# A change to a kernel

A Trainium2 kernel in Tile for eight cores. Each change is traced through the code before it is run; then its result is given, and at the end why.

## The inputs

From the reference program:

~~~python
D_MODEL = 1024
BATCH = 1
SEQ = 512
DEPTH = 1
MEM_LEN = 256
D_MIX = D_MODEL
D_DIFF = D_MIX // 2
D_HGRN = D_MIX // 4
D_XMEM = D_MIX // 4
H_DIFF = 4
DH_DIFF = D_DIFF // (2 * H_DIFF)
H_HGRN = 4
DK_HGRN = D_HGRN // H_HGRN
H_XMEM = 4
DH_XMEM = D_XMEM // H_XMEM
D_IN_PROJ = 3 * D_DIFF + 5 * D_HGRN + D_XMEM
Q_BLOCK = 128
HGRN_CHUNK = 16
N_EXPERTS = 32
TOP_K = 4
D_EXPERT = D_MODEL
SWIGLU_ALPHA = 1.702
SWIGLU_LIMIT = 7.0
MOE_BLOCK = 256
NORM_EPS = 1e-5
kernel_name = "hybrid_diffattn_hgrn2_memxattn_moe_encoder"
_first_inputs = setup_float32
_narrow_inputs = setup_float32
~~~

The reference program's inputs, by name, type and shape, before any split over the cores:

~~~text
x: bfloat16 [1, 512, 1024]
mem: bfloat16 [1, 256, 1024]
w_in: bfloat16 [1, 1024, 3072]
lam_q1: bfloat16 [1, 64]
lam_k1: bfloat16 [1, 64]
lam_q2: bfloat16 [1, 64]
lam_k2: bfloat16 [1, 64]
diff_norm_w: bfloat16 [1, 128]
hgrn_lb_fwd: bfloat16 [2, 256]
hgrn_lb_bwd: bfloat16 [2, 256]
hgrn_norm_w: bfloat16 [1, 256]
w_mem_kv: bfloat16 [1, 1024, 512]
w_o: bfloat16 [1, 1024, 1024]
ln1_g: bfloat16 [1, 1024]
ln1_b: bfloat16 [1, 1024]
router_w: bfloat16 [1, 1024, 32]
router_b: bfloat16 [1, 32]
w_gate_up: bfloat16 [1, 32, 1024, 2048]
b_gate_up: bfloat16 [1, 32, 2048]
w_down: bfloat16 [1, 32, 1024, 1024]
b_down: bfloat16 [1, 32, 1024]
ln2_g: bfloat16 [1, 1024]
ln2_b: bfloat16 [1, 1024]
~~~

## The kernel

This version passes the check below. Parts that the changes do not touch are left out, as marked.

~~~python
from concourse import mybir, bass
BF = mybir.dt.bfloat16
F32 = mybir.dt.float32
I32 = mybir.dt.int32
AF = mybir.ActivationFunctionType
ALU = mybir.AluOpType
AX = mybir.AxisListType
GROUPS = [list(range(8))]
ALPHA = 2.0 ** 0.25
EPS = 1e-5
CAP = 128
def input_shard_spec():
    e = ("core_a", "core_b", "hbm")
    return {
        "w_gate_up": (None, e, None, None),
        "b_gate_up": (None, e, None),
        "w_down": (None, e, None, None),
    }
def dbg(nc, name, ap):
    pass
def kernel(tc, ins, outs):
    nc = tc.nc
    V, S, P, T = nc.vector, nc.scalar, nc.gpsimd, nc.tensor
# ... lines 24 to 30 left out
    SYNC = lambda: mybir.DependencyInfo(mybir.DependencyClass.Sync, mybir.DependencyReason.DATA)
    NOSYNC = lambda: mybir.DependencyInfo(mybir.DependencyClass.NoSync, mybir.DependencyReason.DATA)
    paced = []
    def wload(dst, src, after=None, depth=4):
        d = nc.sync.dma_start(out=dst, in_=src)
        if len(paced) >= depth:
            tc.add_manual_dep(d.ins, paced[-depth].ins.name, SYNC(), reason="pace")
        if paced:
            tc.add_manual_dep(d.ins, paced[-1].ins.name, NOSYNC(), reason="order")
        if after is not None:
            tc.add_manual_dep(d.ins, after.ins.name, SYNC(), reason="gate")
        paced.append(d)
    wgu_d, wdn_d = ins["w_gate_up"][0], ins["w_down"][0]
    def load_gu(e, t):
        return [(t[:, k, :], wgu_d[e, k * 128:(k + 1) * 128, :]) for k in range(8)]
    def load_dn(e, t):
        return [(t[:, k:k + 2, :], wdn_d[e, k * 128:(k + 2) * 128, :].rearrange("(k p) n -> p k n", p=128)) for k in range(0, 8, 2)]
    queue = []
    NPRE, NMID = 7, 5
    def feed(n, after=None):
        for _ in range(n):
            wload(*queue.pop(0), after=after)
            after = None
    used = {}
    def exchange(c, dst, src, **pattern):
        i = used.get(id(c), 0)
        used[id(c)] = i + 1
        inc = c.remote_dma_broadcast_einops(dst, src, remote_sem=c.sems[i], **pattern)
        c.wait_inc(c.sems[i], inc, acquire=[dst])
    from contextlib import ExitStack
    with ExitStack() as es:
# ... lines 62 to 64 left out
        def ps(shape=(128, 512), dt=F32):
            return pp.tile(list(shape), dt, tag="b", name="b")
        ident = cst.tile([128, 128], BF, name="ident")
        identf = cst.tile([128, 128], F32, name="identf")
        hm = cst.tile([128, 512], F32, name="hm")
        gt = cst.tile([32, 128], BF, name="gt")
        bdn = cst.tile([32, 1024], BF, name="bdn")
        l2g = cst.tile([128, 512], BF, name="l2g")
        l2b = cst.tile([128, 512], BF, name="l2b")
        pavg = cst.tile([128, 128], F32, name="pavg")
        epsc = cst.tile([128, 1], F32, name="epsc")
        wguA = wp0.tile([128, 8, 2048], BF, name="wguA", tag="wguA")
        wdn0 = wp0.tile([128, 8, 1024], BF, name="wdn0", tag="wdnA")
        wgu1 = wp0.tile([128, 8, 2048], BF, name="wgu1")
# ... lines 79 to 81 left out
        for i in range(4):
            t = mp.tile([128, 1024], BF, name=f"x{i}", tag="ld", bufs=4)
            nc.sync.dma_start(out=t[:], in_=x[bass.ds(half * (384 - 256 * i) + i * 128, 128), :])
            xs.append(t)
        WC = 128 * 3 + 64 * 6
        wsb = mp.tile([128, 8, WC], BF, name="wsb")
# ... lines 88 to 95 left out
        ms = [mp.tile([128, 1024], BF, name=f"mem{i}") for i in range(2)]
        wkv = mp.tile([128, 8, 128], BF, name="wkv")
        wkv_d = ins["w_mem_kv"][0].rearrange("(k p) n -> p k n", p=128)
        def wpiece(c, n, off, q_):
            (nc.scalar if q_ else nc.sync).dma_start(out=wsb[:, :, c:c + n], in_=w3[:, :, bass.ds(off, n)])
        for pc in pieces[:4]:
# ... lines 102 to 109 left out
        tmpf = mp.tile([128, 128], F32, name="tmpf")
        P.iota(tmpf[:, 0:128], pattern=[[1, 128]], base=0, channel_multiplier=-1, allow_small_or_imprecise_dtypes=True)
        V.tensor_single_scalar(identf[:], tmpf[:, 0:128], 0.0, op=ALU.is_equal)
        jsel = mp.tile([128, 2, 128], BF, name="jsel")
        V.tensor_copy(ident[:], identf[:])
        V.tensor_copy(jsel[:, 0, :], identf[:])
        it2 = mp.tile([128, 128], F32, name="it2")
        P.iota(it2[:], pattern=[[1, 128]], base=-127, channel_multiplier=1, allow_small_or_imprecise_dtypes=True)
        V.tensor_single_scalar(jsel[:, 1, :], it2[:], 0.0, op=ALU.is_equal)
        J = mp.tile([128, 128], BF, name="J")
        V.tensor_copy(J[:], jsel[:, bass.ds(half, 1), :].rearrange("p a b -> p (a b)"))
        lbA, lbB = ins["hgrn_lb_fwd"], ins["hgrn_lb_bwd"]
        lb2 = mp.tile([128, 2, 2], BF, name="lb2")
        for d, src in ((0, lbA), (1, lbB)):
# ... lines 124 to 127 left out
        pa2 = mp.tile([128, 128], F32, name="pa2")
# ... lines 129 to 132 left out
        slt = mp.tile([128, 4], F32, name="slt")
        for i in range(4):
            V.memset(slt[:, i:i + 1], -(2.0 ** (-2.0 * (i + 1))))
        nsl = mp.tile([128, 1], F32, name="nsl")
        V.tensor_copy(nsl[:], slt[:, bass.ds(h, 1)])
        bias = mp.tile([128, 640], F32, name="bias")
        P.iota(bias[:], pattern=[[-1, 640]], base=128, channel_multiplier=1, allow_small_or_imprecise_dtypes=True)
        V.scalar_tensor_tensor(out=bias[:], in0=bias[:], scalar=-1.0, in1=bias[:], op0=ALU.mult, op1=ALU.max)
        V.tensor_scalar(bias[:], bias[:], nsl[:], None, ALU.mult)
        pi = mp.tile([128, 1], I32, name="pi")
        P.iota(pi[:], pattern=[[0, 1]], base=0, channel_multiplier=1)
        masks = [mp.tile([128, 4, 128], BF, name=f"mask{d}") for d in range(2)]
        sbf = mp.tile([128, 1], F32, name="sbf")
        sbi = mp.tile([128, 1], I32, name="sbi")
        odd = mp.tile([128, 1], F32, name="odd")
        tg = mp.tile([128, 2], F32, name="tg")
        tb4 = mp.tile([128, 4, 128], BF, name="tb4")
        for lv, B in enumerate((16, 16, 32, 64)):
            if lv:
                P.iota(tb4[:, lv, :], pattern=[[1, 128 // B], [0, B]], base=0, channel_multiplier=0, allow_small_or_imprecise_dtypes=True)
        same = mp.tile([128, 128], F32, name="same")
        for lv, (B, sh) in enumerate(((16, 4), (16, 4), (32, 5), (64, 6))):
            V.tensor_single_scalar(sbi[:], pi[:], sh, op=ALU.arith_shift_right)
            V.tensor_copy(sbf[:], sbi[:])
            if lv == 0:
                V.tensor_scalar(same[:], tb4[:, 1, :], sbf[:], None, ALU.is_equal)
                V.scalar_tensor_tensor(out=masks[0][:, 0, :], in0=tmpf[:, 0:128], scalar=0.0, in1=same[:], op0=ALU.is_ge, op1=ALU.mult)
                V.scalar_tensor_tensor(out=masks[1][:, 0, :], in0=tmpf[:, 0:128], scalar=0.0, in1=same[:], op0=ALU.is_le, op1=ALU.mult)
            else:
                V.tensor_single_scalar(sbi[:], sbi[:], 1, op=ALU.bitwise_and)
                V.tensor_copy(odd[:], sbi[:])
                V.scalar_tensor_tensor(out=tg[:, 0:1], in0=odd[:], scalar=-1000.0, in1=sbf[:], op0=ALU.mult, op1=ALU.add)
                V.tensor_scalar_add(tg[:, 0:1], tg[:, 0:1], 1.0)
                V.scalar_tensor_tensor(out=tg[:, 1:2], in0=odd[:], scalar=1000.0, in1=sbf[:], op0=ALU.mult, op1=ALU.add)
                V.tensor_scalar_add(tg[:, 1:2], tg[:, 1:2], -1001.0)
                for d in range(2):
                    V.tensor_scalar(masks[d][:, lv, :], tb4[:, lv, :], tg[:, d:d + 1], None, ALU.is_equal)
        lams = mp.tile([128, 4, 64], BF, name="lams")
        for i, nm in enumerate(("lam_q1", "lam_k1", "lam_q2", "lam_k2")):
            P.dma_start(out=lams[:, i, :], in_=ins[nm][0].partition_broadcast(128))
        wcol = mp.tile([128, 2], BF, name="wcol")
        V.memset(wcol[:], 1.0)
        P.dma_start(out=wcol[:, 0:1], in_=ins["diff_norm_w"][0].rearrange("(p o) -> p o", o=1))
        P.dma_start(out=wcol[0:64, 1:2], in_=ins["hgrn_norm_w"][0, bass.ds(h * 64, 64)].rearrange("(p o) -> p o", o=1))
        wo = wp0.tile([128, 4, 2, 1024], BF, name="wo", tag="wdnB")
        wo_d = ins["w_o"][0]
        xr = mp.tile([128, 512], BF, name="xr")
        l1g = mp.tile([128, 512], BF, name="l1g")
        l1b = mp.tile([128, 512], BF, name="l1b")
        rw = mp.tile([128, 8, 32], BF, name="rw")
        rb = mp.tile([128, 32], BF, name="rb")
        def owner_loads():
            wload(wo[:, 0:2, 0, :], wo_d[0:256].rearrange("(h p) n -> p h n", p=128))
            wload(wo[:, 2:4, 0, :], wo_d[256:512].rearrange("(h p) n -> p h n", p=128))
            wload(wo[0:64, :, 1, :], wo_d[512:768].rearrange("(h p) n -> p h n", p=64))
            wload(wo[64:128, :, 1, :], wo_d[768:1024].rearrange("(h p) n -> p h n", p=64))
        def param_loads(after):
            class G:
                def dma_start(self, **kw):
                    d = P.dma_start(**kw)
                    tc.add_manual_dep(d.ins, after.ins.name, NOSYNC(), reason="order")
            P_ = G()
            for n in range(2):
                P_.dma_start(out=xr[n * 64:n * 64 + 32, :], in_=x[bass.ds(pid * 32, 32), n * 512:(n + 1) * 512])
                P_.dma_start(out=xr[n * 64 + 32:n * 64 + 64, :], in_=x[bass.ds(256 + pid * 32, 32), n * 512:(n + 1) * 512])
                for (t, nm) in ((l1g, "ln1_g"), (l1b, "ln1_b"), (l2g, "ln2_g"), (l2b, "ln2_b")):
                    P_.dma_start(out=t[n * 64:(n + 1) * 64, :], in_=ins[nm][0, n * 512:(n + 1) * 512].partition_broadcast(64))
            P_.dma_start(out=rw[:], in_=ins["router_w"][0].rearrange("(k p) n -> p k n", p=128))
            P_.dma_start(out=rb[:], in_=ins["router_b"][0].partition_broadcast(128))
            P_.dma_start(out=bdn[:], in_=ins["b_down"][0])
        owner_loads()
        queue += load_gu(0, wguA) + load_dn(0, wdn0) + load_gu(1, wgu1)
        feed(NPRE)
        wz = cst.tile([128, 512], BF, name="wz")
        V.memset(wz[:], 0.0)
        def warm(n, after=None, src=None):
            b = ps()
            for _ in range(n):
                src_ = wz[:] if src is None else src
                m = T.matmul(b[:, 0:src_.shape[-1]], lhsT=wz[:, 0:128], rhs=src_, start=True, stop=True)
                if after is not None:
                    tc.add_manual_dep(m.ins, after.ins.name, NOSYNC(), reason="warm")
        warm(8)
        xT = cst.tile([128, 8, 512], BF, name="xT", tag="hall")
        for i in range(4):
            pt = ps((128, 1024), BF)
            for k in range(8):
                tr = T.transpose(pt[:, k * 128:(k + 1) * 128], xs[i][:, k * 128:(k + 1) * 128], J[:])
            warm(3, tr)
            src = pt[:].rearrange("p (k t) -> p k t", k=8)
            (V.tensor_copy if i else S.copy)(xT[:, 0:4, i * 128:(i + 1) * 128], src[:, 0:4, :])
            S.copy(xT[:, 4:8, i * 128:(i + 1) * 128], src[:, 4:8, :])
        def proj_T(c, n, ntok, o):
            for k in range(8):
                T.matmul(o, lhsT=wsb[:, k, c:c + n], rhs=xT[:, k, 0:ntok], start=(k == 0), stop=(k == 7))
# ... lines 228 to 236 left out
        cat = [mp.tile([128, 256], BF, name=f"cat{a}") for a in range(2)]
        rs = mp.tile([128, 8], F32, name="rs")
        rstd = mp.tile([128, 8], F32, name="rstd")
        sq = mp.tile([128, 128], F32, name="sq")
        XR = mp.tile([128, 512], BF, name="XR")
        XL = mp.tile([128, 256], BF, name="XL")
        cf = mp.tile([128, 512], F32, name="cf")
        ef = mp.tile([128, 512], F32, name="ef", tag="t2b")
        La = mp.tile([128, 514], F32, name="La")
        Lb = mp.tile([128, 514], F32, name="Lb")
        cfop = V.tensor_scalar(cf[:], bf_[:], -80.0, None, ALU.max)
        S.activation(ef[:], cf[:], AF.Exp, scale=-1.0)
        V.memset(La[64:128, 0:1], 0.0)
        V.memset(Lb[64:128, 0:1], 0.0)
        S.activation(La[0:64, 0:256], ef[0:64, 0:256], AF.Ln, bias=1.0)
        S.activation(La[64:128, 1:513], ef[64:128, :], AF.Ln, bias=1.0)
        lbs = mp.tile([128, 2], F32, name="lbs")
        lbc = mp.tile([128, 2], F32, name="lbc")
        lbd = mp.tile([128, 2], F32, name="lbd")
        op = V.tensor_sub(lbd[:], lb2[:, :, 1], lb2[:, :, 0])
        tc.add_manual_dep(op.ins, cfop.ins.name, NOSYNC(), reason="order")
        V.tensor_scalar(lbd[:], lbd[:], 80.0, -80.0, ALU.min, ALU.max)
        S.activation(lbs[:], lbd[:], AF.Exp)
        V.tensor_scalar_add(lbs[:], lbs[:], 1.0)
        V.reciprocal(lbs[:], lbs[:])
        V.tensor_copy(lbc[0:64, 0:1], lbs[0:64, bass.ds(half, 1)])
        V.tensor_copy(lbc[64:128, 0:1], lbs[64:128, bass.ds(1 - half, 1)])
        V.tensor_scalar(lbc[:, 1:2], lbc[:, 0:1], -1.0, 1.0, ALU.mult, ALU.add)
        V.tensor_scalar_max(lbc[:, 1:2], lbc[:, 1:2], 1e-35)
        S.activation(lbc[:, 1:2], lbc[:, 1:2], AF.Ln)
        S.activation(Lb[0:64, 0:256], ef[0:64, 0:256], AF.Ln, scale=lbc[0:64, 0:1], bias=1.0)
        S.activation(Lb[64:128, 1:513], ef[64:128, :], AF.Ln, scale=lbc[64:128, 0:1], bias=1.0)
        Bx = mp.tile([128, 512], F32, name="Bx")
        V.tensor_tensor_scan(Bx[:, 0:256], Lb[:, 0:256], La[:, 0:256], 0.0, ALU.add, ALU.subtract)
        V.tensor_tensor_scan(Bx[64:128, 256:512], Lb[64:128, 256:512], La[64:128, 256:512], Bx[64:128, 255:256], ALU.add, ALU.subtract)
        V.tensor_tensor(out=cf[0:64, 0:256], in0=cf[0:64, 0:256], in1=La[0:64, 0:256], op=ALU.add)
        V.tensor_tensor(out=cf[64:128, :], in0=cf[64:128, :], in1=La[64:128, 1:513], op=ALU.add)
        S.activation(XL[0:64, :], cf[0:64, 0:256], AF.Exp, scale=-1.0, bias=lbc[0:64, 1:2])
        S.activation(XR[64:128, :], cf[64:128, :], AF.Exp, scale=-1.0, bias=lbc[64:128, 1:2])
        eq = mp.tile([128, 384], F32, name="eq")
        V.tensor_scalar(eq[:], bq[:, 0:384], -80.0, None, ALU.max)
# ... lines 278 to 280 left out
        V.tensor_tensor(out=XR[0:64, 0:256], in0=eq[0:64, 0:256], in1=bq[0:64, 0:256], op=ALU.mult)
        V.tensor_tensor(out=XL[64:128, :], in0=eq[64:128, 0:256], in1=bq[64:128, 0:256], op=ALU.mult)
        qT = mp.tile([128, 256], BF, name="qT")
        kT = mp.tile([128, 512], BF, name="kT")
# ... lines 285 to 291 left out
        for i in range(4):
# ... lines 293 to 295 left out
            v = mp.tile([128, 192], BF, name=f"v{i}")
# ... lines 297 to 300 left out
        Rf = mp.tile([128, 33], F32, name="Rf")
# ... lines 302 to 304 left out
        ar = mp.tile([128, 256], F32, name="ar0")
        V.tensor_tensor(out=ar[:].rearrange("p (j c) -> p j c", c=16), in0=Bx[:, 0:256].rearrange("p (j c) -> p j c", c=16),
                        in1=Rf[:, 1:33:2].unsqueeze(2).to_broadcast([128, 16, 16]), op=ALU.subtract)
        V.tensor_scalar(ar[:], ar[:], 85.0, -85.0, ALU.min, ALU.max)
        Ep = mp.tile([128, 256], BF, name="Ep")
        En = mp.tile([128, 256], BF, name="En")
        S.activation(Ep[:], ar[:], AF.Exp)
        S.activation(En[:], ar[:], AF.Exp, scale=-1.0)
        WR0 = mp.tile([128, 256], BF, name="WR0")
        WL0 = mp.tile([128, 256], BF, name="WL0")
        levop = V.tensor_mul(WR0[:], XR[:, 0:256], Ep[:])
        V.tensor_mul(WL0[:], XL[:], En[:])
        arx = mp.tile([128, 4, 256], F32, name="arx", tag="t4")
# ... lines 318 to 326 left out
        Ex = mp.tile([128, 4, 256], BF, name="Ex", tag="t2a")
        S.activation(Ex[:], arx[:], AF.Exp)
        Wx = mp.tile([128, 4, 256], BF, name="Wx")
# ... lines 330 to 333 left out
        nR = mp.tile([128, 1], F32, name="nR")
        V.tensor_scalar_mul(nR[64:128, :], Rf[64:128, 32:33], -1.0)
        E2 = mp.tile([128, 512], BF, name="E2")
        S.activation(E2[64:128, 0:256], Bx[64:128, 0:256], AF.Exp, bias=Rf[64:128, 32:33], scale=-1.0)
        S.activation(E2[64:128, 256:512], Bx[64:128, 256:512], AF.Exp, bias=nR[64:128, :])
        W2 = mp.tile([128, 512], BF, name="W2")
        V.tensor_mul(W2[64:128, 0:256], E2[64:128, 0:256], XL[64:128, :])
        V.tensor_mul(W2[64:128, 256:512], E2[64:128, 256:512], XR[64:128, 256:512])
        memT = mp.tile([128, 8, 256], BF, name="memT")
# ... lines 343 to 350 left out
        rl = mp.tile([128, 4], F32, name="rl")
        mx = mp.tile([128, 4], F32, name="mx")
        nmx = mp.tile([128, 4], F32, name="nmx")
        for a in range(2):
            for m in range(2):
# ... lines 356 to 358 left out
                sb = mp.tile([128, 512], F32, name="sb", tag="ld", bufs=4)
                V.tensor_tensor_reduce(out=sb[:], in0=b[:], in1=bias[:, 128 - 128 * a:640 - 128 * a], op0=ALU.add, op1=ALU.max, scale=1.0, scalar=-3e38, accum_out=mx[:, i:i + 1])
                V.tensor_scalar_mul(nmx[:, i:i + 1], mx[:, i:i + 1], -1.0)
                e = mp.tile([128, 512], BF, name=f"e{i}")
                exop = S.activation(e[:], sb[:], AF.Exp, bias=nmx[:, i:i + 1], accum_out=rl[:, i:i + 1])
                esb[(a, m)] = e
        mqT = mp.tile([64, 256], BF, name="mqT")
# ... lines 366 to 368 left out
        mkT = mp.tile([64, 256], BF, name="mkT")
# ... lines 370 to 373 left out
        mv = mp.tile([128, 2, 64], BF, name="mv")
# ... lines 375 to 380 left out
        for d in range(2):
            r0, r1 = d * 64, d * 64 + 64
            for pr in range(2):
# ... lines 384 to 394 left out
                am = mp.tile([128, 2, 2, 128], BF, name=f"am{d}{pr}")
# ... lines 396 to 400 left out
        c128f = mp.tile([128, 128], BF, name="c128f")
# ... lines 402 to 404 left out
        c128b = mp.tile([128, 128], BF, name="c128b")
# ... lines 406 to 409 left out
        c256 = mp.tile([128, 2, 256], BF, name="c256")
        S.copy(c256[:], b[:].rearrange("p (s t) -> p s t", s=2))
        lamv = mp.tile([128, 2], F32, name="lamv")
        lamt = mp.tile([128, 64], F32, name="lamt")
        for i in range(2):
            op = V.tensor_tensor_reduce(out=lamt[:], in0=lams[:, 2 * i, :], in1=lams[:, 2 * i + 1, :], op0=ALU.mult, op1=ALU.add, scale=1.0, scalar=0.0, accum_out=lamv[:, i:i + 1])
            tc.add_manual_dep(op.ins, exop.ins.name, NOSYNC(), reason="order")
        S.activation(lamv[:], lamv[:], AF.Exp)
        nlam = mp.tile([128, 1], F32, name="nlam")
        V.scalar_tensor_tensor(out=nlam[:], in0=lamv[:, 0:1], scalar=-1.0, in1=lamv[:, 1:2], op0=ALU.mult, op1=ALU.add)
        V.tensor_scalar_add(nlam[:], nlam[:], -0.2)
        wcf = mp.tile([128, 2], F32, name="wcf")
        op = V.tensor_scalar_mul(wcf[:, 0:1], wcol[:, 0:1], 0.8)
        tc.add_manual_dep(op.ins, exop.ins.name, NOSYNC(), reason="order")
        op = V.tensor_copy(wcf[:, 1:2], wcol[:, 1:2])
        tc.add_manual_dep(op.ins, exop.ins.name, NOSYNC(), reason="order")
        eTs = []
        for a in range(2):
# ... lines 428 to 431 left out
            eT = mp.tile([128, 1024], BF, name="eT", tag="ld", bufs=4)
# ... lines 433 to 438 left out
        mm = mp.tile([128, 6], F32, name="mm")
        V.reduce_max(mm[:, 0:2], b[:].rearrange("p (a k) -> p a k", a=2), axis=AX.X)
        V.tensor_scalar_mul(mm[:, 0:2], mm[:, 0:2], -1.0)
        em = mp.tile([128, 2, 256], BF, name="em")
# ... lines 443 to 445 left out
        rr_ = mp.tile([128, 4], F32, name="rr_")
        V.reciprocal(rr_[:], rl[:])
        V.tensor_scalar(rr_[:, 1:4:2], rr_[:, 1:4:2], nlam[:], None, ALU.mult)
        osb = mp.tile([128, 2, 128], F32, name="osb")
# ... lines 450 to 469 left out
        oh = mp.tile([128, 2, 64], F32, name="oh")
# ... lines 471 to 477 left out
        pt = ps((128, 1024), BF)
# ... lines 479 to 481 left out
        emT = mp.tile([128, 512], BF, name="emT")
# ... lines 483 to 489 left out
        recv1 = mp.tile([128, 8, 2, 32], BF, name="recv1")
        hall = cst.tile([128, 8, 512], BF, name="hall", tag="hall")
        gall = cst.tile([128, 8, 32], F32, name="gall")
        blk = ExitStack()
        c1 = blk.enter_context(tc.collective(replica_groups=GROUPS, shared_outs=[recv1[:], hall[:], gall[:]], sems=3))
        send1 = mp.tile([128, 8, 2, 32], BF, name="send1")
        pt = ps((128, 1024), BF)
# ... lines 497 to 513 left out
        def layer_norm(pool, y, g, tagp):
            st = pool.tile([128, 6], F32, name=tagp + "st")
            mvv = pool.tile([128, 2], F32, name=tagp + "mv")
            sm = pool.tile([128, 4], F32, name=tagp + "sm")
# ... lines 518 to 528 left out
        y1 = mp.tile([128, 512], F32, name="y1", tag="t2b")
        V.scalar_tensor_tensor(out=y1[:], in0=xr[:], scalar=ALPHA, in1=b[:], op0=ALU.mult, op1=ALU.add)
        gl = [[pp.tile([128, 4, 128], F32, tag="b", name=f"gl{ty}{hf}") for hf in range(2)] for ty in range(2)]
        for ty in range(2):
# ... lines 533 to 536 left out
        hb = cst.tile([128, 512], BF, name="hb")
        hlo = mp.tile([128, 512], BF, name="hlo")
        V.scalar_tensor_tensor(out=hb[:], in0=y1[:], scalar=r1, in1=l1b[:], op0=ALU.mult, op1=ALU.add)
        hop = V.scalar_tensor_tensor(out=hm[:], in0=y1[:], scalar=r1, in1=l1b[:], op0=ALU.mult, op1=ALU.add)
        V.tensor_tensor(out=hlo[:], in0=hm[:], in1=hb[:], op=ALU.subtract)
# ... lines 542 to 544 left out
        hT = mp.tile([128, 2, 4, 128], BF, name="hT", tag="t2a")
        for i, hh in enumerate((hb, hlo)):
            pt = ps((128, 1024), BF)
            for j in range(4):
                T.transpose(pt[:, j * 128:(j + 1) * 128], hh[:, j * 128:(j + 1) * 128], ident[:])
            S.copy(hT[:, i], pt[:, 0:512].rearrange("p (j t) -> p j t", j=4))
        b = ps()
        for i in range(2):
            for k in range(8):
                n, j = k // 4, k % 4
                for dd in range(2):
                    T.matmul(b[dd * 64:(dd + 1) * 64, 0:32], lhsT=hT[:, i, j, n * 64:(n + 1) * 64], rhs=rw[:, k, :], start=(i == 0 and k == 0), stop=(i == 1 and k == 7))
        warm(7)
        lg = mp.tile([128, 32], F32, name="lg")
        V.tensor_tensor(out=lg[:], in0=b[:, 0:32], in1=rb[:], op=ALU.add)
        m8 = mp.tile([128, 8], F32, name="m8")
        V.max(m8[:], lg[:])
        rn = mp.tile([128, 2], F32, name="rn")
        V.tensor_scalar_mul(rn[:, 0:1], m8[:, 0:1], -1.0)
        eg2 = mp.tile([128, 32], F32, name="eg2")
        aexp = S.activation(eg2[:], lg[:], AF.Exp, bias=rn[:, 0:1])
        tl = S.preload_act_table_set("silu_and_others")
        tc.add_manual_dep(tl.ins, aexp.ins.name, NOSYNC(), reason="table")
        gsum = cst.tile([128, 2], F32, name="gsum")
        gts = cst.tile([128, 32], F32, name="gts")
# ... lines 570 to 575 left out
        gbf = mp.tile([128, 32], BF, name="gbf")
        V.tensor_copy(gbf[:], gts[:])
        ptg = ps((128, 1024), BF)
        T.transpose(ptg[0:32, 0:128], gbf[:], ident[:])
        V.tensor_copy(gt[:], ptg[0:32, 0:128])
        mixer.close()
        wp2 = es.enter_context(tc.sbuf_pool(name="w2", bufs=1, reuse_waits="tile"))
        wgu2 = wp2.tile([128, 8, 2048], BF, name="wgu2")
        wdn2 = wp2.tile([128, 8, 1024], BF, name="wdn2")
        kp = es.enter_context(tc.sbuf_pool(name="moe", bufs=1, reuse_waits="tile"))
        wdn1 = wp0.tile([128, 8, 1024], BF, name="wdn1", tag="wdnB")
        queue += load_dn(1, wdn1) + load_gu(2, wgu2) + load_dn(2, wdn2)
        feed(1, hop)
        feed(len(queue), gop)
        ut = kp.tile([64, 2, 64], BF, name="ut")
        itu = kp.tile([64, 2, 64], F32, name="itu")
        P.iota(itu[:], pattern=[[0, 2], [1, 64]], base=0, channel_multiplier=-1, allow_small_or_imprecise_dtypes=True)
        V.tensor_single_scalar(ut[:], itu[:], 0.0, op=ALU.is_gt)
        onb = kp.tile([64, 128], BF, name="onb")
        V.memset(onb[:], 1.0)
        iot = kp.tile([128, 128], BF, name="iot")
        P.iota(iot[:], pattern=[[1, 128]], base=1, channel_multiplier=0, allow_small_or_imprecise_dtypes=True)
        mk = kp.tile([128, 8, 4], BF, name="mk")
        mkop = V.tensor_single_scalar(mk[:], gall[:, :, bass.ds(pid * 4, 4)], 0.0, op=ALU.is_gt)
        g4 = kp.tile([64, 8, 4], F32, name="g4")
        V.tensor_copy(g4[:], gall[0:64, :, bass.ds(pid * 4, 4)])
        warm(3)
        b = ps()
        pos = b[:, 0:32].rearrange("p (r e) -> p r e", e=4)
        pm0 = T.matmul(pos, lhsT=ut[:].rearrange("p a t -> p (a t)"), rhs=mk[0:64], start=True, stop=False, skip_group_check=True)
        tc.add_manual_dep(pm0.ins, zop.ins.name, NOSYNC(), reason="order")
        for r in range(7):
            T.matmul(pos[:, r + 1:8, :], lhsT=onb[:], rhs=mk[0:64, r:r + 1, :].to_broadcast([64, 7 - r, 4]), start=False, stop=(r == 6), skip_group_check=True)
        bc = ps()
        for r in range(8):
            T.matmul(bc[:, 0:4], lhsT=onb[:], rhs=mk[0:64, r, :], start=(r == 0), stop=(r == 7))
        cnt = kp.tile([128, 4], I32, name="cnt")
        V.tensor_scalar(cnt[:], bc[:, 0:4], 1.0, float(CAP), ALU.max, ALU.min)
        pm = kp.tile([128, 8, 4], F32, name="pm")
        V.scalar_tensor_tensor(out=pm[:], in0=pos, scalar=1.0, in1=mk[:], op0=ALU.add, op1=ALU.mult)
        ghl = kp.tile([64, 8, 4, 2], BF, name="ghl")
        glo = kp.tile([64, 8, 4], F32, name="glo")
        V.tensor_copy(ghl[:, :, :, 0], g4[:])
        V.tensor_tensor(out=glo[:], in0=g4[:], in1=ghl[:, :, :, 0], op=ALU.subtract)
        V.tensor_copy(ghl[:, :, :, 1], glo[:])
        Pm = kp.tile([128, 4, 8, 128], BF, name="Pm")
        bia = kp.tile([128, 1024, 2], BF, name="bia")
        P.memset(bia[:], 0.0)
        P.memset(bia[0:5, :, 1], 1.0)
        P.dma_start(out=bia[0:4].rearrange("e c t -> e (c t)"), in_=ins["b_gate_up"][0])
        sel = kp.tile([128, 4, 128], BF, name="sel")
        P.memset(sel[:], 1.0)
        ise = kp.tile([4, 4, 128], F32, name="ise")
        P.iota(ise[:], pattern=[[-1, 4], [0, 128]], base=0, channel_multiplier=1, allow_small_or_imprecise_dtypes=True)
        P.tensor_single_scalar(sel[0:4], ise[:], 0.0, op=ALU.is_equal)
        mpp = es.enter_context(tc.sbuf_pool(name="moe2", bufs=1, reuse_waits="tile"))
        regs, xgs, ys, pts, gss, yts = [], [], [], [], [], []
        wgus, wdns = [wguA, wgu1, wgu2], [wdn0, wdn1, wdn2]
        gelu = []
        xev = []
        def gather(e):
            for r in range(8):
                op = V.tensor_scalar(Pm[:, e, r, :], iot[:], pm[:, r, e:e + 1], None, ALU.is_equal)
                if xev:
                    tc.add_manual_dep(op.ins, xev[-1].ins.name, NOSYNC(), reason="order")
            xg = mpp.tile([128, 8, 128], BF, name="xg", tag="xg", bufs=2)
            bs = [ps(), ps()]
            for r in range(8):
                for j in range(4):
                    for n in range(2):
                        T.matmul(bs[n][:, j * 128:(j + 1) * 128], lhsT=hall[n * 64:(n + 1) * 64, r, j * 128:(j + 1) * 128],
                                 rhs=Pm[n * 64:(n + 1) * 64, e, r, :], start=(r == 0 and j == 0), stop=(r == 7), skip_group_check=True)
            xev.append(V.tensor_copy(xg[:, 0:4, :], bs[0][:].rearrange("p (j s) -> p j s", j=4)))
            S.copy(xg[:, 4:8, :], bs[1][:].rearrange("p (j s) -> p j s", j=4))
            xgs.append(xg)
            rv = T.value_load(cnt[0:1, e:e + 1], min_val=1, max_val=CAP)
            sr = T.shape_register(e)
            T.move_shape([sr], [[(1, rv)]])
            regs.append(sr)
        def gate_up(e, between=None, mid=None):
            wgu, xg, sr = wgus[e], xgs[e], regs[e]
            act = mpp.tile([128, 8, 128], BF, name="act", tag="act", bufs=2)
            bias_mm = lambda ty, cc: dict(lhsT=bia[:, cc:cc + 128, ty], rhs=sel[:, e, :].shape_from_register(sr))
            if between:
                for hf in range(2):
                    for ty in range(2):
                        for c in range(4):
                            T.matmul(gl[ty][(hf + e) % 2][:, c, :].shape_from_register(sr), **bias_mm(ty, (hf * 4 + c) * 128), start=(c == 0), stop=False, skip_group_check=True)
                for k in range(8):
                    between(k)
                    for hf in range(2):
                        for ty in range(2):
                            for c in range(4):
                                cc = (hf * 4 + c) * 256
                                T.matmul(gl[ty][(hf + e) % 2][:, c, :].shape_from_register(sr), lhsT=wgu[:, k, cc + ty:cc + 256:2],
                                         rhs=xg[:, k, :].shape_from_register(sr), start=False, stop=(k == 7), skip_group_check=True)
            for hf in range(2):
                pr = (hf + e) % 2
                if hf and mid:
                    mid()
                for ty in (() if between else range(2)):
                    for c in range(4):
                        o_ = gl[ty][pr][:, c, :].shape_from_register(sr)
                        cc = (hf * 4 + c) * 256
                        T.matmul(o_, **bias_mm(ty, cc // 2), start=True, stop=False)
                        for k in range(8):
                            T.matmul(o_, lhsT=wgu[:, k, cc + ty:cc + 256:2], rhs=xg[:, k, :].shape_from_register(sr), start=False, stop=(k == 7))
                gg = mpp.tile([128, 4, 128], BF, name="gg", tag="gg", bufs=2)
                ll = mpp.tile([128, 4, 128], BF, name="ll", tag="ll", bufs=2)
                V.tensor_scalar(gg[:], gl[0][pr][:], 7.0, None, ALU.min)
                gelu.append(S.activation(gg[:], gg[:], AF.Silu, scale=1.702))
                V.tensor_scalar(ll[:], gl[1][pr][:], 8.0, -6.0, ALU.min, ALU.max)
                V.tensor_mul(act[:, hf * 4:hf * 4 + 4, :], ll[:], gg[:])
            return act
        def slots(e):
            b = ps()
            for r in range(8):
                T.matmul(b[:, 0:2], lhsT=Pm[0:64, e, r, :], rhs=ghl[:, r, e, :], start=(r == 0), stop=(r == 7))
            gs = mpp.tile([128, 3], F32, name="gs", tag="gs", bufs=4)
            V.tensor_copy(gs[:, 0:2], b[:, 0:2])
            V.tensor_add(gs[:, 2:3], gs[:, 0:1], gs[:, 1:2])
            V.tensor_scalar_mul(gs[:, 2:3], gs[:, 2:3], 1.0 / 1.702)
            gss.append(gs[:, 2:3])
            pt = ps((128, 1024), BF)
            for r in range(8):
                T.transpose(pt[:, r * 64:(r + 1) * 64], Pm[0:64, e, r, :], ident[0:64, 0:64])
            PT = mpp.tile([128, 512], BF, name=f"PT{e}")
            S.copy(PT[:], pt[:, 0:512])
            pts.append(PT)
        def down(e, act):
            pr, sr = e % 2, regs[e]
            for k in range(8):
                for c in range(8):
                    o_ = gl[c // 4][pr][:, c % 4, :].shape_from_register(sr)
                    T.matmul(o_, lhsT=wdns[e][:, k, c * 128:(c + 1) * 128], rhs=act[:, k, :].shape_from_register(sr),
                             start=(k == 0 and c % 4 == 0), stop=(k == 7), skip_group_check=True)
            yT = mpp.tile([128, 8, 128], BF, name="yT")
            yts.append(yT)
            V.tensor_copy(yT[:, 0:4, :], gl[0][pr][:])
            S.copy(yT[:, 4:8, :], gl[1][pr][:])
        def turn(e):
            yT = yts[e]
            y = mpp.tile([128, 1024], BF, name=f"y{e}")
            for n in range(2):
                pt = ps((128, 1024), BF)
                for c in range(4):
                    T.transpose(pt[:, c * 128:(c + 1) * 128], yT[:, n * 4 + c, :], ident[:])
                if n:
                    S.mul(y[:, 512:1024], pt[:, 0:512], gss[e])
                else:
                    V.tensor_scalar(y[:, 0:512], pt[:, 0:512], gss[e], None, ALU.mult)
            ys.append(y)
        def combine(es_, dst, c0, cn, s_, acc=False):
            b = ps()
            for i, e in enumerate(es_):
                for n in range(2):
                    T.matmul(b[n * 64:(n + 1) * 64, 0:cn], lhsT=pts[e][:, s_ * 64:(s_ + 1) * 64], rhs=ys[e][:, n * 512 + c0:n * 512 + c0 + cn],
                             start=(i == 0), stop=(i == len(es_) - 1))
            if acc:
                V.tensor_tensor(out=dst[:, s_, :], in0=b[:, 0:cn], in1=dst[:, s_, :], op=ALU.add)
                return
            (V.tensor_copy if s_ % 2 else S.copy)(dst[:, s_, :], b[:, 0:cn])
        warm(2)
        gather(0)
        warm(3)
        act = gate_up(0)
        wgu3 = wp0.tile([128, 8, 2048], BF, name="wgu3", tag="wguA")
        queue += load_gu(3, wgu3)
        feed(8)
        wgus.append(wgu3)
        slots(0)
        gather(1)
        down(0, act)
        wdn3 = wp0.tile([128, 8, 2, 512], BF, name="wdn3", tag="wdnA")
        wd3 = wdn_d[3].rearrange("(k p) (n q c) -> p q k n c", p=128, n=2, q=2)
        queue += [(wdn3[:, k:k + 4, q_, n * 256:(n + 1) * 256], wd3[:, q_, k:k + 4, n]) for q_ in range(2) for k in range(0, 8, 4) for n in range(2)]
        feed(8)
        act = gate_up(1, mid=lambda: turn(0))
        slots(1)
        gather(2)
        down(1, act)
        slots(2)
        turn(1)
        xch = wp0.tile([128, 4, 8, 512], BF, name="xch", tag="wgu1")
        fin = wp0.tile([128, 4, 8, 256], BF, name="fin", tag="wdnB")
        for s_ in range(8):
            combine((0, 1), xch[:, 0], 0, 512, s_)
        act = gate_up(2)
        gather(3)
        slots(3)
        down(2, act)
        blk2 = ExitStack()
        c2 = blk2.enter_context(tc.collective(replica_groups=GROUPS, shared_outs=[xch[:, 2:4], fin[:]], sems=5))
        exchange(c2, xch[:, 2], xch[:, 0], rearrange="R p S f -> S p R f")
        tc.add_manual_dep(c2.last_trigger.ins, paced[-3].ins.name, SYNC(), reason="behind the weights")
        act = gate_up(3, between=lambda k: k == 1 and turn(2))
        tl = S.preload_act_table_set("natural_log_exp_and_others")
        tc.add_manual_dep(tl.ins, gelu[-1].ins.name, NOSYNC(), reason="table")
        sb_, rb_ = [xch[:, i].rearrange("p r (h f) -> p (r h f)", h=2).rearrange("p (h r f) -> p h r f", h=2, r=8) for i in (1, 3)]
        y3 = mpp.tile([128, 2, 512], BF, name="y3")
        def down3(q_, ks):
            for k in ks:
                for n in range(2):
                    T.matmul(gl[n][1 - q_][:, 0:2].rearrange("p a b -> p (a b)"), lhsT=act[:, k, :], rhs=wdn3[:, k, q_, n * 256:(n + 1) * 256], start=(k == 0), stop=(k == 7))
        def scale3(q_):
            for n in range(2):
                g = gl[n][1 - q_][:, 0:2].rearrange("p a b -> p (a b)")
                if n:
                    S.mul(y3[:, q_, 256:512], g, gss[3])
                else:
                    V.tensor_scalar(y3[:, q_, 0:256], g, gss[3], None, ALU.mult)
        def part(b, e, y, q_, s_, first):
            for n in range(2):
                T.matmul(b[n * 64:(n + 1) * 64, 0:256], lhsT=pts[e][:, s_ * 64:(s_ + 1) * 64], rhs=y(n), start=first, stop=not first)
        ye2 = lambda q_: lambda n: ys[2][:, n * 512 + q_ * 256:n * 512 + q_ * 256 + 256]
        ye3 = lambda q_: lambda n: y3[:, q_, n * 256:(n + 1) * 256]
        def head(q_):
            bs = [ps() for _ in range(3)]
            for s_ in range(3):
                part(bs[s_], 2, ye2(q_), q_, s_, True)
            return bs
        def finish(q_, bs):
            for s_ in range(8):
                if s_ >= 3:
                    b = ps()
                    part(b, 2, ye2(q_), q_, s_, True)
                else:
                    b = bs[s_]
                part(b, 3, ye3(q_), q_, s_, False)
                (V.tensor_copy if s_ % 2 else S.copy)(sb_[:, q_, s_, :], b[:, 0:256])
            exchange(c2, rb_[:, q_], sb_[:, q_], rearrange="R p S f -> S p R f")
        bs = head(0)
        warm(4)
        down3(0, range(4))
        warm(2)
        down3(0, range(4, 8))
        scale3(0)
        down3(1, range(8))
        scale3(1)
        finish(0, bs)
        finish(1, head(1))
        bo = ps()
        for n in range(2):
            T.matmul(bo[n * 64:(n + 1) * 64, :], lhsT=gt[:, 0:64], rhs=bdn[:, n * 512:(n + 1) * 512], start=True, stop=False, skip_group_check=True)
        for r in range(8):
            T.matmul(bo[:], lhsT=ident[:], rhs=xch[:, 2, r, :], start=False, stop=False, skip_group_check=True)
        y2 = mpp.tile([128, 512], F32, name="y2")
        st2 = mpp.tile([128, 2, 6], F32, name="st2")
        for q_ in range(2):
            c0 = q_ * 256
            for r in range(8):
                T.matmul(bo[:, c0:c0 + 256], lhsT=ident[:], rhs=rb_[:, q_, r, :], start=False, stop=(r == 7), skip_group_check=True)
            V.scalar_tensor_tensor(out=y2[:, c0:c0 + 256], in0=bo[:, c0:c0 + 256], scalar=gsum[:, 1:2], in1=hm[:, c0:c0 + 256], op0=ALU.mult, op1=ALU.add)
            V.bn_stats(st2[:, q_, :], y2[:, c0:c0 + 256])
        dbg(nc, "y2", y2[:])
        sched.close()
        mv2 = mpp.tile([128, 2], F32, name="mv2")
        sm2 = mpp.tile([128, 4], F32, name="sm2")
        V.bn_aggr(mv2[:], st2[:])
        V.scalar_tensor_tensor(out=mv2[:, 1:2], in0=mv2[:, 0:1], scalar=mv2[:, 0:1], in1=mv2[:, 1:2], op0=ALU.mult, op1=ALU.add)
        pb = ps()
        T.matmul(pb[:, 0:2], lhsT=pavg[:], rhs=mv2[:], start=True, stop=True)
        V.tensor_copy(sm2[:, 0:2], pb[:, 0:2])
        V.scalar_tensor_tensor(out=sm2[:, 2:3], in0=sm2[:, 0:1], scalar=sm2[:, 0:1], in1=sm2[:, 1:2], op0=ALU.mult, op1=ALU.subtract)
        S.activation(sm2[:, 3:4], sm2[:, 2:3], AF.Ln, bias=epsc[:], scale=-1.0)
        S.activation(sm2[:, 3:4], sm2[:, 3:4], AF.Exp, scale=-0.5)
        ob = mpp.tile([128, 2, 256], BF, name="ob")
        for q_ in range(2):
            c0 = q_ * 256
            V.scalar_tensor_tensor(out=y2[:, c0:c0 + 256], in0=y2[:, c0:c0 + 256], scalar=sm2[:, 0:1], in1=l2g[:, c0:c0 + 256], op0=ALU.subtract, op1=ALU.mult)
        q = [nc.sync, nc.scalar]
        i = 0
        for q_ in range(2):
            c0 = q_ * 256
            V.scalar_tensor_tensor(out=ob[:, q_, :], in0=y2[:, c0:c0 + 256], scalar=sm2[:, 3:4], in1=l2b[:, c0:c0 + 256], op0=ALU.mult, op1=ALU.add)
            fq = fin[:, q_]
            exchange(c2, fq, ob[:, q_, :], repeat="R p f -> S p R f")
            if q_ == 1:
                blk2.close()
            for n in range(2):
                cs = slice(n * 512 + c0, n * 512 + c0 + 256)
                for A in range(2):
                    q[i % 2].dma_start(out=out[0, A * 256:A * 256 + 256, cs].rearrange("(r i) f -> i r f", i=32), in_=fq[n * 64 + A * 32:n * 64 + A * 32 + 32, :, :])
                    i += 1
~~~

## The check

Each version is built for the chip and then run in the instruction-level simulator with its race detector on. The run must end, and the outputs must be finite and agree with the reference within bounds. A version can fail by a data race, a semaphore race, a deadlock, NaN or inf, wrong values, a read of memory that it has not written, or a refusal by the build. The simulator fills memory that was never written with NaN and refuses most reads of bytes that still belong to an earlier tile. Tile gives a tile its slot at its first write; tiles of one tag take their slots in the order in which the code first writes them, while other ready work may be reordered; a deadlock over slots is found when the kernel is built.

## Change 1, to the kernel above

~~~diff
--- before.py
+++ after.py
@@ -205,11 +205,10 @@
         feed(NPRE)
         wz = cst.tile([128, 512], BF, name="wz")
         V.memset(wz[:], 0.0)
-        def warm(n, after=None, src=None):
-            b = ps()
+        def warm(n, after=None, bank=None):
+            b = ps() if bank is None else bank
             for _ in range(n):
-                src_ = wz[:] if src is None else src
-                m = T.matmul(b[:, 0:src_.shape[-1]], lhsT=wz[:, 0:128], rhs=src_, start=True, stop=True)
+                m = T.matmul(b[:], lhsT=wz[:, 0:128], rhs=wz[:], start=True, stop=True)
                 if after is not None:
                     tc.add_manual_dep(m.ins, after.ins.name, NOSYNC(), reason="warm")
         warm(8)
@@ -611,8 +610,12 @@
             T.matmul(bc[:, 0:4], lhsT=onb[:], rhs=mk[0:64, r, :], start=(r == 0), stop=(r == 7))
         cnt = kp.tile([128, 4], I32, name="cnt")
         V.tensor_scalar(cnt[:], bc[:, 0:4], 1.0, float(CAP), ALU.max, ALU.min)
+        most = kp.tile([128, 1], F32, name="most")
+        mosti = kp.tile([128, 1], I32, name="mosti")
         pm = kp.tile([128, 8, 4], F32, name="pm")
         V.scalar_tensor_tensor(out=pm[:], in0=pos, scalar=1.0, in1=mk[:], op0=ALU.add, op1=ALU.mult)
+        V.reduce_max(most[:], bc[:, 0:4], axis=AX.X)
+        V.tensor_copy(mosti[:], most[:])
         ghl = kp.tile([64, 8, 4, 2], BF, name="ghl")
         glo = kp.tile([64, 8, 4], F32, name="glo")
         V.tensor_copy(ghl[:, :, :, 0], g4[:])
@@ -760,6 +763,71 @@
         fin = wp0.tile([128, 4, 8, 256], BF, name="fin", tag="wdnB")
         for s_ in range(8):
             combine((0, 1), xch[:, 0], 0, 512, s_)
+        pmf = kp.tile([128, 8], F32, name="pmf")
+        ghlF = kp.tile([64, 8, 2], BF, name="ghlF")
+        gsF = kp.tile([128, 3], F32, name="gsF")
+        xgF, ggF, llF, selF = xgs[1], yts[1][:, 0:2], yts[1][:, 2:4], yts[1][:, 4]
+        PmF, ptF, yF, actF = Pm[:, 0], pts[0], ys[0], ys[1][:].rearrange("p (k s) -> p k s", k=8)
+        wF8 = xch[:, 1]
+        wF4 = xch[:, 1].rearrange("p r f -> p (r f)").rearrange("p (k n) -> p k n", k=4)
+        def further(e):
+            V.tensor_scalar_add(pmf[:], pmf[:], -float(CAP))
+            for r in range(8):
+                V.tensor_scalar(PmF[:, r, :], iot[:], pmf[:, r:r + 1], None, ALU.is_equal)
+            bs = [ps(), ps()]
+            for r in range(8):
+                for j in range(4):
+                    for n in range(2):
+                        T.matmul(bs[n][:, j * 128:(j + 1) * 128], lhsT=hall[n * 64:(n + 1) * 64, r, j * 128:(j + 1) * 128],
+                                 rhs=PmF[n * 64:(n + 1) * 64, r, :], start=(r == 0 and j == 0), stop=(r == 7), skip_group_check=True)
+            for n in range(2):
+                V.tensor_copy(xgF[:, 4 * n:4 * n + 4, :], bs[n][:].rearrange("p (j s) -> p j s", j=4))
+            for q_ in range(4):
+                nc.sync.dma_start(out=wF8, in_=wgu_d[bass.ds(e, 1), :, q_ * 512:(q_ + 1) * 512].rearrange("o (k p) n -> p (o k) n", p=128))
+                b = ps()
+                for ty in range(2):
+                    for c in range(2):
+                        o_ = b[:, (ty * 2 + c) * 128:(ty * 2 + c + 1) * 128]
+                        cc = q_ * 256 + c * 128
+                        T.matmul(o_, lhsT=bia[:, cc:cc + 128, ty], rhs=selF, start=True, stop=False)
+                        for k in range(8):
+                            T.matmul(o_, lhsT=wF8[:, k, c * 256 + ty:c * 256 + 256:2], rhs=xgF[:, k, :], start=False, stop=(k == 7))
+                b4 = b[:].rearrange("p (t c s) -> p t c s", t=2, c=2)
+                V.tensor_scalar(ggF, b4[:, 0], 7.0, None, ALU.min)
+                S.activation(ggF, ggF, AF.Silu, scale=1.702)
+                V.tensor_scalar(llF, b4[:, 1], 8.0, -6.0, ALU.min, ALU.max)
+                V.tensor_mul(actF[:, 2 * q_:2 * q_ + 2, :], llF, ggF)
+            b = ps()
+            for r in range(8):
+                T.matmul(b[:, 0:2], lhsT=PmF[0:64, r, :], rhs=ghlF[:, r, :], start=(r == 0), stop=(r == 7))
+            V.tensor_copy(gsF[:, 0:2], b[:, 0:2])
+            V.tensor_add(gsF[:, 2:3], gsF[:, 0:1], gsF[:, 1:2])
+            V.tensor_scalar_mul(gsF[:, 2:3], gsF[:, 2:3], 1.0 / 1.702)
+            pt = ps((128, 1024), BF)
+            for r in range(8):
+                T.transpose(pt[:, r * 64:(r + 1) * 64], PmF[0:64, r, :], ident[0:64, 0:64])
+            S.copy(ptF[:], pt[:, 0:512])
+            bs = [ps(), ps()]
+            for kh in range(2):
+                nc.sync.dma_start(out=wF4, in_=wdn_d[bass.ds(e, 1), kh * 512:(kh + 1) * 512, :].rearrange("o (k p) n -> p (o k) n", p=128))
+                for k in range(4):
+                    for n in range(2):
+                        T.matmul(bs[n][:], lhsT=actF[:, kh * 4 + k, :], rhs=wF4[:, k, n * 512:(n + 1) * 512], start=(kh == 0 and k == 0), stop=(kh == 1 and k == 3))
+            for n in range(2):
+                V.tensor_scalar(yF[:, n * 512:(n + 1) * 512], bs[n][:], gsF[:, 2:3], None, ALU.mult)
+            for s_ in range(8):
+                b = ps()
+                for n in range(2):
+                    T.matmul(b[n * 64:(n + 1) * 64, :], lhsT=ptF[:, s_ * 64:(s_ + 1) * 64], rhs=yF[:, n * 512:(n + 1) * 512], start=True, stop=True)
+                V.tensor_tensor(out=xch[:, 0, s_, :], in0=b[:], in1=xch[:, 0, s_, :], op=ALU.add)
+        over = nc.values_load(mosti[0:1, 0:1], min_val=0, max_val=512)
+        with tc.If(over > CAP):
+            with tc.For_i(0, 4) as e_:
+                V.tensor_copy(pmf[:], pm[:, :, bass.ds(e_, 1)].rearrange("p r o -> p (r o)"))
+                V.tensor_copy(selF, sel[:, bass.ds(e_, 1), :].rearrange("p o s -> p (o s)"))
+                V.tensor_copy(ghlF[:], ghl[:, :, bass.ds(e_, 1), :].rearrange("p r o t -> p (r o) t"))
+                with tc.For_i(0, 3):
+                    further(e_)
         act = gate_up(2)
         gather(3)
         slots(3)
@@ -768,7 +836,7 @@
         c2 = blk2.enter_context(tc.collective(replica_groups=GROUPS, shared_outs=[xch[:, 2:4], fin[:]], sems=5))
         exchange(c2, xch[:, 2], xch[:, 0], rearrange="R p S f -> S p R f")
         tc.add_manual_dep(c2.last_trigger.ins, paced[-3].ins.name, SYNC(), reason="behind the weights")
-        act = gate_up(3, between=lambda k: k == 1 and turn(2))
+        act = gate_up(3, between=lambda k: turn(2) if k == 1 else k == 7 and warm(4))
         tl = S.preload_act_table_set("natural_log_exp_and_others")
         tc.add_manual_dep(tl.ins, gelu[-1].ins.name, NOSYNC(), reason="table")
         sb_, rb_ = [xch[:, i].rearrange("p r (h f) -> p (r h f)", h=2).rearrange("p (h r f) -> p h r f", h=2, r=8) for i in (1, 3)]
@@ -805,18 +873,16 @@
                 (V.tensor_copy if s_ % 2 else S.copy)(sb_[:, q_, s_, :], b[:, 0:256])
             exchange(c2, rb_[:, q_], sb_[:, q_], rearrange="R p S f -> S p R f")
         bs = head(0)
-        warm(4)
-        down3(0, range(4))
-        warm(2)
-        down3(0, range(4, 8))
+        bo = ps()
+        warm(2, bank=bo)
+        for n in range(2):
+            T.matmul(bo[n * 64:(n + 1) * 64, :], lhsT=gt[:, 0:64], rhs=bdn[:, n * 512:(n + 1) * 512], start=True, stop=False, skip_group_check=True)
+        down3(0, range(8))
         scale3(0)
         down3(1, range(8))
         scale3(1)
         finish(0, bs)
         finish(1, head(1))
-        bo = ps()
-        for n in range(2):
-            T.matmul(bo[n * 64:(n + 1) * 64, :], lhsT=gt[:, 0:64], rhs=bdn[:, n * 512:(n + 1) * 512], start=True, stop=False, skip_group_check=True)
         for r in range(8):
             T.matmul(bo[:], lhsT=ident[:], rhs=xch[:, 2, r, :], start=False, stop=False, skip_group_check=True)
         y2 = mpp.tile([128, 512], F32, name="y2")
~~~

### Trace

**Step 1. The hunks, in order.**
- `warm`: loses `src`, gains `bank`. It writes all 512 fp32 columns of a tag "b" bank, or of the given one.
- Counts: `most` (F32 [128,1]) and `mosti` (I32 [128,1]) in `kp`; `bc` gets a second reader.
- Before `gate_up(2)`: `pmf`, `ghlF`, `gsF` in `kp`; `further` reuses `xgs[1]`, `yts[1]`, `Pm[:, 0]`, `pts[0]`, `ys[0]`, `ys[1]`, `xch[:, 1]`; a `values_load`, a `tc.If` and two nested `For_i`.
- `gate_up(3)`: `warm(4)` at k == 7.
- Tail: `bo` is taken and seeded before `down3`; two warms go, and `down3(0, ...)` is one call.

**Step 2. The new `warm`.** Does any caller still pass `src`? The printed calls are `warm(8)`, `warm(3, tr)`, `warm(7)`, `warm(3)`, `warm(2)`, `warm(4)` and `warm(2, bank=bo)`: none does. Calls in left-out lines cannot be judged. With `src=None` the old width was 512, as `b[:]` is now. `wz` is set by `V.memset(wz[:], 0.0)` before.

**Step 3. `most` and `mosti`.** `V.reduce_max(most[:], bc[:, 0:4], ...)` has one PSUM input, which VectorE may read. `bc` is complete after r = 7, and all 128 rows are written, since `onb` is [64,128] and gives M = 128. The copy to I32 writes SBUF; the counts are at most 8 × 64 = 512, exact in fp32, so `max_val=512` holds. The longer life of `bc` ends on a VectorE instruction that needs nothing later.

**Step 4. Space and late tiles.** Each row grows by 4 + 4 + 32 + 32 + 12 bytes, about 160 after padding: small. May `kp` gain tags after `mpp` was opened? `wz = cst.tile(...)` and `hb = cst.tile(...)` are likewise new tags in an outer pool after `mp` is in use, so pool sizes are not frozen at the opening of the next pool.

**Step 5. Stale handles in `further`: do the reused tiles still hold their slots?**
- `xg` has two bufs: e = 0 takes one, e = 1 the other, and e = 2 the first again. `xgs[1]` is displaced only by `gather(3)`, which follows the If.
- `yT` has one buf: `yts[1]` is displaced by `down(2, act)`, also after the If.
- `y0`, `y1`, `PT0` have their own names. Their last earlier readers are the `combine((0, 1), ...)` calls.
- `Pm[:, 0]` was last read by `slots(0)`.

`xgs[2]`, needed by `gate_up(2)`, is not touched. `xch[:, 1]` is written as `sb_` only in `finish`, and peers write only `xch[:, 2:4]` and `fin`, behind the later collective. No live data is overwritten.

**Step 6. Shapes in `further`.** `wF8` is [128,8,512] and the DMA brings 8 row blocks of 512 columns. For q_ = 0, c = 0 the bias column is 0; for q_ = 1, c = 1 it is 384; for q_ = 3, c = 1 it is 896, matching `(hf * 4 + c) * 128` for chunk 7. `c * 256 + ty:c * 256 + 256:2` gives 128 columns. `b4[:, 0]` is [128,2,128], as are `ggF` and `llF`. `wF4` is [128,4,1024], and each `bs[n]` takes 512 columns. In the gate bank four groups run one after another, each starting with `start=True`. The Trainium skill's PSUM page states that this clears bits, not data, so finished groups survive. The 64-row gathers put n into separate banks, so two row tiles never share one.

One question stays: `"p r o -> p (r o)"` on `pm[:, :, bass.ds(e_, 1)]` merges stride 4 with a size-1 dimension, and the `wdn_d` slice merges a k of 4 in the same way. A dimension of count 1 adds no address, so a single step describes the result; whether the builder takes it cannot be read from the printed lines.

**Step 7. Is the branch entered?** `over > CAP` needs an expert with more than 128 tokens. On average 512 × 4 / 32 = 64 fall on each. The old kernel clamps `cnt` to 128 and drops any others, yet passes, which suggests no significant overflow. If it were entered, `pm` holds 1..count, or 0 where unselected. After −128, −256 and −384 it meets `iot` 1..128, so three trips cover 129..512, and each trip adds its own part to `xch[:, 0]`. Both paths are sensible.

**Step 8. Can the If block on slots?** Tag "b" has four `gl` tiles living across it. `further` holds at most two others plus one: the `bs` pair ends on copies before the gate banks, and the last pair is read before the combine banks. The weights queued before (`wgu3`, `wdn3`) wait on `wguA` and `wdn0`, whose last readers `gate_up(0)` and `down(0, act)` precede the If. `xch` waits on `gate_up(1)`. Nothing before the If needs anything after it. Tile makes the semaphores for the If and the loop edges. The manual edge from `paced[-3]` to the trigger points backward in program order, as does `xev[-1]` to `gather(3)`: no cycle.

**Step 9. `warm(4)` at k == 7.** Its own bank is outside the four `gl` banks, so its `start=True` cannot clear an open gate group. At that point `turn(2)` has used two banks, released by the copies to `y2`, so a slot comes free.

**Step 10. `bo` early: are there enough banks?** Four `gl`, three from `head(0)` and `bo` make eight. The old code held the same number when `warm(4)` ran after `head(0)`. Now `bo` stays. In `finish(0)`, s_ = 3 needs a bank; `bs[0]` is released after s_ = 0, and the `gl` banks after `scale3(1)`, which needs only `act`, `wdn3` and `gss[3]`. The middle trip, s_ = 5, and s_ = 7 have later releases still. `head(1)` takes three with seven available beside `bo`. No cycle.

**Step 11. `bo` values.** The two warms write zeros; the n = 0 bias matmul with `start=True` clears quadrants 0 and 1, and n = 1 clears 2 and 3. All 512 columns are overwritten. Later writers of `bo` use `start=False`. The PSUM page states that a zero region is confined to its bank, so starts in `gl` or `ps()` banks leave `bo` alone. `gt` and `bdn` were written long before. The matmuls are ordered on TensorE, and VectorE reads `bo` only at `y2`.

**Step 12. The joined `down3`.** k = 0 starts and k = 7 stops, as in the two halves. The removed warms carried no wait or data.

**Step 13. Weighing.** No fault is established. The riskiest new access is the early `bo` seed held across `finish`; it closes on `start=True` for both halves and on `bs[0]` and `gl` being released without it. The remaining doubt is the building of the If with nested loops and size-1 groupings. The forecast is a pass, with a build refusal next.

Verdict before the run: it passes the check (chance of passing: 77 in 100).

### Result

The version deadlocked.

~~~text
concourse.bass_interp.DeadlockException: Deadlock detected!
Tile b_2019 (needed by I-1982, BassTileConditionalBlock from kernel.py::824) is waiting for a slot of tag 'b' (without tag= or offset=, a tile's tag is its name) of pool 'ps' (bufs=8); only 4 of that tag's slots are held (by gl00_865, gl01_866, gl10_867, gl11_868), but this control-flow block can't start until as many are free as its body uses.
If the tiles on a line above must be live at the same time, raise bufs= for their tag or give some of them another tag.
Core 0, ins I-2332, InstMatmult from kernel.py::683 deadlocked waiting for instruction I-1982, BassTileConditionalBlock from kernel.py::824 to start in instruction I-2332
Core 0, ins I-2333, InstMatmult from kernel.py::685 deadlocked waiting for instruction I-2332, InstMatmult from kernel.py::683 to start in instruction I-2333
Core 0, ins I-2334, InstMatmult from kernel.py::685 deadlocked waiting for instruction I-2333, InstMatmult from kernel.py::685 to start in instruction I-2334
Core 0, ins I-2335, InstMatmult from kernel.py::685 deadlocked waiting for instruction I-2334, InstMatmult from kernel.py::685 to start in instruction I-2335
Core 0, ins I-2341, InstMatmult from kernel.py::683 deadlocked waiting for instruction I-2340, InstMatmult from /op
~~~

## Trying a fix

The message says that tag 'b' of pool 'ps' has 8 slots, that gl00, gl01, gl10 and gl11 hold 4, and that the conditional block cannot start until as many are free as its body uses. Each further body makes 2 + 4 + 1 + 1 + 2 + 8 = 18 ps() tiles. The four gl tiles live on into gate_up(2), so at most 4 slots can ever be free. Step 8 counted tiles live at once, but the block reserves more than that before it starts. The ps() calls in further set this off; the InstMatmult lines for line 683 are waiters, and the last is cut. The body must make at most four such tiles. Reusing its first pair, with one bf16 tile for the transposes, makes three and leaves the four gate banks alone.

~~~diff
--- before.py
+++ after.py
@@ -785,5 +785,5 @@
             for q_ in range(4):
                 nc.sync.dma_start(out=wF8, in_=wgu_d[bass.ds(e, 1), :, q_ * 512:(q_ + 1) * 512].rearrange("o (k p) n -> p (o k) n", p=128))
-                b = ps()
+                b = bs[q_ % 2]
                 for ty in range(2):
                     for c in range(2):
@@ -798,5 +798,5 @@
                 V.tensor_scalar(llF, b4[:, 1], 8.0, -6.0, ALU.min, ALU.max)
                 V.tensor_mul(actF[:, 2 * q_:2 * q_ + 2, :], llF, ggF)
-            b = ps()
+            b = bs[0]
             for r in range(8):
                 T.matmul(b[:, 0:2], lhsT=PmF[0:64, r, :], rhs=ghlF[:, r, :], start=(r == 0), stop=(r == 7))
@@ -808,5 +808,4 @@
                 T.transpose(pt[:, r * 64:(r + 1) * 64], PmF[0:64, r, :], ident[0:64, 0:64])
             S.copy(ptF[:], pt[:, 0:512])
-            bs = [ps(), ps()]
             for kh in range(2):
                 nc.sync.dma_start(out=wF4, in_=wdn_d[bass.ds(e, 1), kh * 512:(kh + 1) * 512, :].rearrange("o (k p) n -> p (o k) n", p=128))
@@ -817,5 +816,5 @@
                 V.tensor_scalar(yF[:, n * 512:(n + 1) * 512], bs[n][:], gsF[:, 2:3], None, ALU.mult)
             for s_ in range(8):
-                b = ps()
+                b = bs[s_ % 2]
                 for n in range(2):
                     T.matmul(b[n * 64:(n + 1) * 64, :], lhsT=ptF[:, s_ * 64:(s_ + 1) * 64], rhs=yF[:, n * 512:(n + 1) * 512], start=True, stop=True)
~~~

The body now makes three tag 'b' tiles against four slots that can be free, so the block can start. Each reuse of a bank follows the reads of its former contents and begins with start=True, and Tile orders those writes after the reads. The eight-bank tail after head(0) is outside the block and releases in order. The remaining risk is a fault hidden behind this one, in the scheduling of the nested loops or in state held across them. Chance of passing: 77 in 100.

The patched version passed the check.

The run confirms that the block starts with three tag "b" tiles in its body; it was not run on a chip. "The body must make at most four such tiles" is stronger than the run shows: the message does not say how use is counted. The patch cures the fault for the check. Likely the branch was not entered, so the reuse inside it is not proven.

## Why change 1 failed

The rule comes from the message: this control-flow block can start only when as many slots of tag "b" are free as its whole body uses. The message does not say whether that is every tile made or a smaller number above four. Before the change, `gate_up(2)` followed the `combine((0, 1), ...)` calls in straight-line code, where each `ps()` tile waited for one slot and could take one that an earlier tile had released.

On a chip. The build stops while the instructions are being ordered, so no program exists and nothing reaches a chip.

The trace in hindsight. Step 8 went wrong. It asked the right question, "Can the If block on slots?", and closed it with "`further` holds at most two others plus one". It assumed, unchecked, that a conditional block takes slots one by one as straight-line code does. "Nothing before the If needs anything after it" was also too weak a test: the `gl` tiles are held before the If, and their next users come after it.

An If is scheduled as a discrete unit, which should have prompted a count of the whole body against the four free slots. Step 13 carried the error on: it ranked the early `bo` seed as the riskiest access and gave the block's banks no weight.

The trace named no second fault. Its doubt about size-1 groupings did not come true: the patched version keeps `"p r o -> p (r o)"` and `"o (k p) n -> p (o k) n"`, and the build took both.

To carry over. When the body of a Tile control-flow block allocates pool tiles, compare what it uses of each tag with the slots left by tiles live across the block. Counting every tile that the body uses is the safe count where the exact one is not known; a few tiles named once and used again keep it small.
